# A change to a kernel

A Trainium2 kernel in raw Bass. Each change is traced through the code before it is run; then its result is given, and at the end why.

## The inputs

From the reference program:

~~~python
D_MODEL = 1024
BATCH = 1
SEQ = 512
DEPTH = 1
MEM_TOKENS = 256
D_FF = 2816
NORM_EPS = 1e-6
GDN_HEADS = 4
GDN_HEAD_DIM = 128
GDN_WIDTH = GDN_HEADS * GDN_HEAD_DIM
GDN_CONV = 4
GDN_CHUNK = 64
MOBA_HEADS = 4
MOBA_HEAD_DIM = 64
MOBA_WIDTH = MOBA_HEADS * MOBA_HEAD_DIM
MOBA_BLOCK = 256
MOBA_TOPK = 3
MOBA_Q_BLOCK = 128
MEM_HEADS = 4
MEM_HEAD_DIM = 64
MEM_WIDTH = MEM_HEADS * MEM_HEAD_DIM
D_MIX = GDN_WIDTH + MOBA_WIDTH + MEM_WIDTH
IN_SPLITS = (GDN_WIDTH, GDN_WIDTH, GDN_WIDTH, GDN_WIDTH, GDN_HEADS, GDN_HEADS,
             MOBA_WIDTH, MOBA_WIDTH, MOBA_WIDTH, MEM_WIDTH)
kernel_name = "hymba_gdn_moba_macaron_layer"
_drawn_inputs = setup_inputs
def setup_inputs(seed: int = 0) -> dict:
    key = jax.random.key(seed)
    ks = jax.random.split(key, 24)
    f32 = jnp.float32
    L = DEPTH
    d_in = sum(IN_SPLITS)
    def dense(k, fan_in, fan_out):
        return jax.random.normal(k, (L, fan_in, fan_out), f32) * fan_in ** -0.5
    def gain(k, n):
        return 1.0 + 0.02 * jax.random.normal(k, (L, n), f32)
    dt = jnp.exp(jax.random.uniform(ks[8], (L, GDN_HEADS), f32, math.log(1e-3), math.log(1e-1)))
    return {
        "x": jax.random.normal(ks[0], (BATCH, SEQ, D_MODEL), f32),
        "mem": jax.random.normal(ks[1], (BATCH, MEM_TOKENS, D_MODEL), f32),
        "ffn1_norm": gain(ks[2], D_MODEL),
        "ffn1_w_gate": dense(ks[3], D_MODEL, D_FF),
        "ffn1_w_up": dense(ks[4], D_MODEL, D_FF),
        "ffn1_w_down": dense(ks[5], D_FF, D_MODEL),
        "mix_norm": gain(ks[6], D_MODEL),
        "w_in": dense(ks[7], D_MODEL, d_in),
        "gdn_conv_w": jax.random.normal(ks[9], (L, GDN_CONV, 3 * GDN_WIDTH), f32) * GDN_CONV ** -0.5,
        "gdn_a_log": jnp.log(jax.random.uniform(ks[10], (L, GDN_HEADS), f32, 1.0, 16.0)),
        "gdn_dt_bias": dt + jnp.log(-jnp.expm1(-dt)),
        "gdn_out_norm": gain(ks[11], GDN_HEAD_DIM),
        "moba_q_norm": gain(ks[12], MOBA_HEAD_DIM),
        "moba_k_norm": gain(ks[13], MOBA_HEAD_DIM),
        "mem_norm": gain(ks[14], D_MODEL),
        "w_mem_kv": dense(ks[15], D_MODEL, 2 * MEM_WIDTH),
        "mem_q_norm": gain(ks[16], MEM_HEAD_DIM),
        "mem_k_norm": gain(ks[17], MEM_HEAD_DIM),
        "w_out": dense(ks[18], D_MIX, D_MODEL),
        "ffn2_norm": gain(ks[19], D_MODEL),
        "ffn2_w_gate": dense(ks[20], D_MODEL, D_FF),
        "ffn2_w_up": dense(ks[21], D_MODEL, D_FF),
        "ffn2_w_down": dense(ks[22], D_FF, D_MODEL),
    }
def setup_inputs(seed=0):
    import zlib
    import numpy as np
    out = dict(_drawn_inputs(seed))
    spreads = {}
    factors = {'ffn1_norm': 5.773,
     'mix_norm': 4.022,
     'gdn_out_norm': 20.352,
     'moba_q_norm': 196.241,
     'moba_k_norm': 144.86,
     'mem_norm': 32.981,
     'mem_q_norm': 27.458,
     'mem_k_norm': 33.616,
     'ffn2_norm': 34.517}
    for name, (base, spread) in spreads.items():
        noise = np.random.default_rng([zlib.crc32(name.encode()), seed]).standard_normal(out[name].shape)
        drawn = base * np.exp(spread * noise) if base else spread * noise
        out[name] = __import__('jax').numpy.asarray(drawn.astype(out[name].dtype))
    for name, factor in factors.items():
        out[name] = (out[name] * factor).astype(out[name].dtype)
    return out
~~~

## The kernel

This version passes the check below. Parts that the changes do not touch are left out, as marked.

~~~python
from contextlib import ExitStack
import concourse.bass as bass
from concourse import mybir
F32 = mybir.dt.float32
F32R = mybir.dt.float32r
ALU = mybir.AluOpType
ACT = mybir.ActivationFunctionType
AX = mybir.AxisListType
P = 128
T = 512
NC_ = T // P
D = 1024
KD = D // P
M = 256
MC = M // P
FG = 2816 // 256
H = 4
DH = 64
EPS = 1e-6
SCALE = DH ** -0.5
LEVELS = 7
SLOPES = [2.0 ** (-8.0 * (h + 1) / H) for h in range(H)]
U_FFN = [2, 2 + 3 * FG + 12 + 4]
U_IN = 2 + 3 * FG
U_OUT = U_IN + 12
UNITS = U_FFN[1] + 3 * FG
RAW = 2
RING = 3
EARLY = 4
C_ID, C_UP, C_ONE, C_NEG, C_LEV = 0, P, 2 * P, 3 * P, 4 * P
C_REL = C_LEV + LEVELS * P
C_SEL = C_REL + T
C_N = C_SEL + 2
S_G1, S_GM, S_G2, S_GMEM = 0, KD, 2 * KD, 3 * KD
S_CONV = 4 * KD
S_OG = S_CONV + 12 * 4
S_MQ, S_MK, S_CQ, S_CK = S_OG + 1, S_OG + 2, S_OG + 3, S_OG + 4
S_ALOG = S_OG + 5
S_DT = S_ALOG + H
S_N = S_DT + H
def build(nc, stream, x_in, mem_in, ab_in, small_in, const_in, out):
    with ExitStack() as ctx:
        arena_bytes = 208 * 1024
        arena = ctx.enter_context(nc.sbuf_tensor("arena", [P, (arena_bytes - 600) // 4], F32))
        base = (nc.sbuf_base - arena_bytes + 600 + 255) // 256 * 256
        cursor = [base]
        def place(name, shape, dt=F32, at=None):
            size = 4
            for n in shape[1:]:
                size *= n
            if at is None:
                at = cursor[0]
                cursor[0] += (size + 31) // 32 * 32
            return nc.alloc_sbuf_tensor_at(name, shape, dt, offset=at), at, at + (size + 31) // 32 * 32
        def sem(name):
            return ctx.enter_context(nc.semaphore(name))
        x, _, _ = place("x", [P, KD, T])
        ahi, a_hi0, _ = place("ahi", [P, KD, T], F32R)
        alo, a_lo0, _ = place("alo", [P, KD, T], F32R)
        raw, _, _ = place("raw", [P, RAW, 2048])
        whi, whi_at, _ = place("whi", [P, RING, 2048], F32R)
        wlo, wlo_at, _ = place("wlo", [P, RING, 2048], F32R)
        rbc, _, _ = place("rbc", [P, T])
        cst, _, _ = place("cst", [P, C_N])
        small, _, _ = place("small", [P, S_N])
        abr, _, _ = place("abr", [P, KD, 8])
        abhi, _, _ = place("abhi", [P, KD, 8], F32R)
        ablo, _, _ = place("ablo", [P, KD, 8], F32R)
        rtm, _, _ = place("rtm", [P, 3, NC_])
        rmem, _, _ = place("rmem", [P, 2, MC])
        msq_, _, _ = place("stat_mean", [P, 48])
        root, _, _ = place("stat_root", [P, 48])
        newt, _, _ = place("stat_newton", [P, 48])
        inv0, _, _ = place("stat_inv", [P, 48])
        rqk, _, _ = place("rqk", [P, 8, NC_])
        ratt, _, _ = place("ratt", [P, 6, NC_, 2])
        rmk, _, _ = place("rmk", [P, 2, MC, 2])
        gain_qk, _, _ = place("gain_qk", [P, 2])
        gates, _, _ = place("gates", [P, 16, 16])
        rowmax, _, _ = place("rowmax", [P, 4])
        negmax, _, _ = place("negmax", [P, 4])
        rowsum, _, _ = place("rowsum", [P, 2, 2 * H])
        rowinv, _, _ = place("rowinv", [P, 2 * H])
        cursor[0] = (cursor[0] + 255) // 256 * 256
        mid = cursor[0]
        qkv, _, _ = place("qkv", [P, 12, T])
        z, z_at, _ = place("z", [P, H, T])
        mq, _, _ = place("mq", [P, 2, T])
        mk, _, _ = place("mk", [P, 2, T])
        cq, _, _ = place("cq", [P, 2, T])
        mv, _, _ = place("mv", [P, NC_, M])
        ck, _, _ = place("ck", [P, 2, M])
        cv, _, _ = place("cv", [P, MC, M])
        kt, kt_at, _ = place("kt", [P, NC_, H, P])
        pt, pt_at, _ = place("pt", [P, NC_, H, P])
        xt, xt_at, _ = place("xt", [P, NC_, H, P])
        dec, dec_at, _ = place("dec", [P, H, P])
        at_, _, _ = place("at", [P, 2, H, P])
        top = cursor[0]
        assert top <= base + arena_bytes - 600, (top, base + arena_bytes)
        cin, _, nxt = place("cin", [P, 2, T + 4], at=kt_at)
        cout, _, _ = place("cout", [P, 2, T], at=nxt)
        sqk, _, _ = place("sqk", [P, 4, T], at=xt_at)
        sqa, _, _ = place("sqa", [P, 4, T], at=z_at)
# ... lines 105 to 111 left out
        sc, _, nxt = place("sc", [P, 2, T], at=a_hi0)
        ptr, _, _ = place("ptr", [P, 2, NC_, P], at=nxt)
        rsb, _, nxt = place("rsb", [P, H, P], at=a_lo0)
        vsb, _, nxt = place("vsb", [P, H, P], at=nxt)
        state, _, _ = place("state", [P, 2, H, P], at=nxt)
        yt, _, _ = place("yt", [P, 4, T], at=a_lo0 + 4 * T * 4)
        gbuf, _, nxt = place("gbuf", [P, 2, T], at=mid)
        hhi, _, nxt = place("hhi", [P, 4, T], F32R, at=nxt)
        hlo, _, nxt = place("hlo", [P, 4, T], F32R, at=nxt)
        sqx, _, _ = place("sqx", [P, KD, T], at=z_at)
        memx, _, nxt = place("memx", [P, KD, M], at=kt_at)
        memhi, _, nxt = place("memhi", [P, KD, M], F32R, at=nxt)
        memlo, _, nxt = place("memlo", [P, KD, M], F32R, at=nxt)
        memsq, _, _ = place("memsq", [P, KD, M], at=xt_at)
        msum, _, nxt2 = place("msum", [P, M], at=pt_at + 1024)
        mksq, _, _ = place("mksq", [P, 2, M], at=nxt2)
        ahi2, _, _ = place("ahi2", [P, KD, T], F32R, at=kt_at)
        alo2, _, _ = place("alo2", [P, KD, T], F32R, at=z_at)
        sqx2, _, _ = place("sqx2", [P, KD, T], at=mid + 2 * T * 4)
        x_hi, x_lo, x_sq = (ahi, ahi, ahi2), (alo, alo, alo2), (sqx, sqx, sqx2)
        yn, _, _ = place("yn", [P, T], at=dec_at)
        abt, _, _ = place("abt", [8, T], at=dec_at)
        assert nxt <= top
        psum = [ctx.enter_context(nc.psum_tensor(f"bank{i}", [P, T], F32)) for i in range(8)]
# ... lines 136 to 144 left out
        def col(c):
            return small[:, c:c + 1]
        (G_A, G_B, G_NEG, G_EXP, G_LN, G_G, G_EB, G_BETA, G_GC, G_GL, G_GT, G_EG, G_EGL, G_ET,
         G_RKB, G_SR) = range(16)
        G_GK = G_LN
        G_IRK, G_LB = G_NEG, G_EXP
# ... lines 151 to 154 left out
        def gcol(n, h, c):
            return gates[:, n, h * NC_ + c:h * NC_ + c + 1]
        cst_in, masks_in, small_sem, ab_sem, out_done = (
            sem(n) for n in ("cst_in", "masks_in", "small_sem", "ab_sem", "out_done"))
        mem_sems = [sem(f"mem_in{i}") for i in range(4)]
        piece_in = [sem(f"piece_in{i}") for i in range(6)]
        piece_hi, piece_lo = sem("piece_hi"), sem("piece_lo")
        gain_ready, cv_raw = sem("gain_ready"), sem("cv_raw")
        x_sem = [sem(f"x_in{i}") for i in range(4)]
        raw_in = [sem(f"raw_in{i}") for i in range(RAW)]
        w_hi, w_lo, w_used = sem("w_hi"), sem("w_lo"), sem("w_used")
        cv_ready = sem("cv_ready")
        dve_chain = sem("dve_chain")
        ab_hi, ab_lo = sem("ab_hi"), sem("ab_lo")
        mem_hi, mem_lo, mem_sq, mem_sum, mem_stat = (
            sem(n) for n in ("mem_hi", "mem_lo", "mem_sq", "mem_sum", "mem_stat"))
        ck_ps, cv_ps, rm_ready = (sem(n) for n in ("ck_ps", "cv_ps", "rm_ready"))
        ck_raw, ck_sq, rmk_ready, ckbc_ps, ck_ready = (
            sem(n) for n in ("ck_raw", "ck_sq", "rmk_ready", "ckbc_ps", "ck_ready"))
        mean_ready, root_ready = sem("mean_ready"), sem("root_ready")
        a_hi, a_lo, sq_ready, stat_done = sem("a_hi"), sem("a_lo"), sem("sq_ready"), sem("stat_done")
        rtm_ready, rbc_ps, r_ready = sem("rtm_ready"), sem("rbc_ps"), sem("r_ready")
        gate_done, gate_scaled, silu_done, up_done = (
            sem(n) for n in ("gate_done", "gate_scaled", "silu_done", "up_done"))
# ... lines 179 to 193 left out
        sum_ready = sem("sum_ready")
# ... lines 195 to 205 left out
        LAST = LEVELS - 1
# ... lines 207 to 212 left out
        STAT_BANKS = [(6, 7), (4, 5), (4, 5)]
        PREP_BANKS = [(3, 4, 5, 6), (3, 4, 5, 6), (7, 2, 1, 0), (7, 4, 5, 6)]
        MK_BANKS = (3, 6)
        INV_BANKS = [((3, 4), (5, 6)), ((4, 5), (6, 7))]
# ... lines 217 to 220 left out
        NJ = len(jobs)
        JC = 2 * H
        block = ctx.enter_context(nc.Block())
        @block.sync
        def _(sp):
            sp.dma_start(small[:], small_in).then_inc(small_sem, 16)
            def part(u, c0, c1, done):
                sp.dma_start(raw[:, u % RAW, c0:c1], stream[u:u + 1, :, c0:c1].rearrange("o p n -> (o p) n")
                             ).then_inc(done, 16)
            for i in range(4):
                part(0, 512 * i, 512 * i + 512, piece_in[i] if i < 3 else raw_in[0])
                sp.dma_start(memx[:, 2 * i:2 * i + 2, :], mem_in[:, 2 * i:2 * i + 2, :]).then_inc(mem_sems[i], 16)
            part(1, 0, 1024, piece_in[3])
            part(1, 1024, 2048, raw_in[1])
            sp.wait_ge(w_lo, 1)
            for i in range(4):
                if i % 2 == 0:
                    part(2, 512 * i, 512 * i + 1024, piece_in[4] if i == 0 else raw_in[0])
                sp.dma_start(x[:, 2 * i:2 * i + 2, :], x_in[:, 2 * i:2 * i + 2, :]).then_inc(x_sem[i], 16)
            sp.wait_ge(w_lo, 2)
            part(3, 0, 1024, piece_in[5])
            part(3, 1024, 2048, raw_in[1])
            sp.dma_start(cst[:, 0:C_LEV], const_in[:, 0:C_LEV]).then_inc(cst_in, 16)
            sp.dma_start(cst[:, C_SEL:C_N], const_in[:, C_SEL:C_N]).then_inc(cst_in, 16)
            sp.dma_start(abr[:], ab_in).then_inc(ab_sem, 16)
            sp.dma_start(cst[:, C_LEV:C_SEL], const_in[:, C_LEV:C_SEL]).then_inc(masks_in, 16)
            with sp.Fori(2, UNITS // RAW) as i:
                for s in range(RAW):
                    sp.wait_ge(w_lo, RAW * i + (s + 1 - RAW))
                    sp.dma_start(raw[:, s, :], stream[bass.ds(i * RAW + s, 1), :, :].rearrange("o p n -> (o p) n")
                                 ).then_inc(raw_in[s], 16)
            for d in range(KD):
                sp.wait_ge(x_added, 2 * KD * FG - KD + d + 1)
                sp.dma_start(out[:, d, :], x[:, d, :]).then_inc(out_done, 16)
            sp.wait_ge(out_done, 16 * KD)
        @block.gpsimd
        def _(pool):
            period = RAW * RING
            MIX = U_IN // period * period + period
            MIX_END = (U_OUT + 2) // period * period + period
            def split(u, count):
                pool.wait_ge(w_hi, count + 1)
                nc.gpsimd.tensor_tensor(wlo[:, u % RING, :], raw[:, u % RAW, :],
                                        whi[:, u % RING, :].bitcast(F32), ALU.subtract).then_inc(w_lo, 1)
            pool.wait_ge(w_lo, EARLY)
            for s in range(EARLY, period):
                split(s, s)
            with pool.Fori(1, MIX // period) as i:
# ... lines 269 to 302 left out
        def _(act):
            A = nc.scalar
# ... lines 305 to 311 left out
            def sqrt(n, width):
                act.wait_ge(mean_ready, n + 1)
                A.activation(root[:, 0:width], msq_[:, 0:width], ACT.Sqrt).then_inc(root_ready, 1)
            def x_parts(stage, gain, ready, unit=None):
# ... lines 316 to 318 left out
                    ready(d)
                    x_high(stage, gain, d)
                    x_square(stage, d)
            act.wait_ge(small_sem, 16)
            A.activation(gain_qk[:, 0:1], col(S_MQ), ACT.Copy, scale=col(S_MK)).then_inc(gain_ready, 1)
            A.activation(gain_qk[:, 1:2], col(S_CQ), ACT.Copy, scale=col(S_CK)).then_inc(gain_ready, 1)
            def part_hi(u, c0, c1, landed, count, done):
                act.wait_ge(landed, count)
                A.activation(whi[:, u % RING, c0:c1], raw[:, u % RAW, c0:c1], ACT.Copy).then_inc(done, 1)
            for i in range(4):
                if i < 3:
                    part_hi(0, 512 * i, 512 * i + 512, piece_in[i], 16, piece_hi)
                else:
                    part_hi(0, 1536, 2048, raw_in[0], 16, w_hi)
                act.wait_ge(mem_sems[i], 16)
                for k in (2 * i, 2 * i + 1):
                    A.activation(memhi[:, k, :], memx[:, k, :], ACT.Copy, scale=col(S_GMEM + k)).then_inc(mem_hi, 1)
            part_hi(1, 0, 1024, piece_in[3], 16, piece_hi)
            part_hi(1, 1024, 2048, raw_in[1], 16, w_hi)
            def x_high(stage, gain, d):
                A.activation(x_hi[stage][:, d, :], x[:, d, :], ACT.Copy, scale=col(gain + d)).then_inc(a_hi, 1)
            def x_square(stage, d):
                A.activation(x_sq[stage][:, d, :], x[:, d, :], ACT.Square).then_inc(sq_ready, 1)
            for d in range(KD):
                if d == 0:
                    part_hi(2, 0, 1024, piece_in[4], 16, piece_hi)
                if d == 4:
                    part_hi(2, 1024, 2048, raw_in[0], 32, w_hi)
                act.wait_ge(x_sem[d // 2], 16)
                x_high(0, S_G1, d)
                if d == 5:
                    act.wait_ge(cv_ps, MC)
                    for c in range(MC):
                        A.activation(cv[:, c, :], psum[6 + c][:, 0:M], ACT.Copy).then_inc(cv_raw, 1)
            for d in range(4):
                x_square(0, d)
            act.wait_ge(w_used, 1)
            part_hi(3, 0, 1024, piece_in[5], 16, piece_hi)
            part_hi(3, 1024, 2048, raw_in[1], 32, w_hi)
            for d in range(4, KD):
                x_square(0, d)
            weight_hi(4)
            sqrt(0, NC_)
            act.wait_ge(ck_ps, 1)
            for j in range(2):
                A.activation(ck[:, j, :], psum[4 + j][:, 0:M], ACT.Copy).then_inc(ck_raw, 1)
                A.activation(mksq[:, j, :], psum[4 + j][:, 0:M], ACT.Square).then_inc(ck_sq, 1)
            A.activation(memsq[:, :, :], memx[:, :, :], ACT.Square).then_inc(mem_sq, 1)
            act.wait_ge(ab_sem, 16)
            A.activation(abhi[:], abr[:], ACT.Copy).then_inc(ab_hi, 1)
            def ffn_last(f, units):
                n0, u0 = 2 * FG * f, U_FFN[f]
                i = FG - 1
                for a in range(2):
                    act.wait_ge(gate_scaled, 2 * i + (n0 + a + 1))
                    A.activation(gbuf[:, a, :], gbuf[:, a, :], ACT.Silu).then_inc(silu_done, 1)
                act.wait_ge(w_used, 3 * i + (u0 - 1))
                for a in range(2):
                    act.wait_ge(h_done, 2 * i + (n0 + a + 1))
# ... lines 378 to 557 left out
        def _(dve):
            V = nc.vector
            links = [0]
            def link(ins):
                links[0] += 1
                ins.then_inc(dve_chain, 1)
                dve.wait_ge(dve_chain, links[0])
            def mean(n, src, dst, scale):
                V.tensor_scalar(dst, src, scale, EPS, ALU.mult, ALU.add).then_inc(mean_ready, 1)
                dve.wait_ge(mean_ready, n + 1)
# ... lines 568 to 575 left out
            def x_low(stage, gain, d):
                dve.wait_ge(a_hi, KD * stage + d + 1)
                V.scalar_tensor_tensor(out=x_lo[stage][:, d, :], in0=x[:, d, :], scalar=col(gain + d),
                                       in1=x_hi[stage][:, d, :].bitcast(F32), op0=ALU.mult,
                                       op1=ALU.subtract).then_inc(a_lo, 1)
            def sum_tiles(sq, done):
                link(V.tensor_tensor(sq[:, 0:4, :], sq[:, 0:4, :], sq[:, 4:8, :], ALU.add))
                link(V.tensor_tensor(sq[:, 0:2, :], sq[:, 0:2, :], sq[:, 2:4, :], ALU.add))
                V.tensor_tensor(sq[:, 0, :], sq[:, 0, :], sq[:, 1, :], ALU.add).then_inc(done, 1)
            def x_stat(stage, n):
                if stage == 0:
                    dve.wait_ge(sq_ready, 4)
                    link(V.tensor_tensor(sqx[:, 0:2, :], sqx[:, 0:2, :], sqx[:, 2:4, :], ALU.add))
                    part_lo(3, 0, 1024, piece_hi, 6, piece_lo)
                    part_lo(3, 1024, 2048, w_hi, 4, w_lo)
                    dve.wait_ge(sq_ready, KD)
                    link(V.tensor_tensor(sqx[:, 4:6, :], sqx[:, 4:6, :], sqx[:, 6:8, :], ALU.add))
                    link(V.tensor_tensor(sqx[:, 0:2, :], sqx[:, 0:2, :], sqx[:, 4:6, :], ALU.add))
                    V.tensor_tensor(sqx[:, 0, :], sqx[:, 0, :], sqx[:, 1, :], ALU.add).then_inc(sum_ready, 1)
                else:
                    dve.wait_ge(sq_ready, KD * (stage + 1))
                    sum_tiles(x_sq[stage], sum_ready)
                dve.wait_ge(stat_done, stage + 1)
                mean(n, psum[STAT_BANKS[stage][0]][:, 0:NC_], msq_[:, 0:NC_], 1.0 / D)
                rsqrt(n, NC_, rtm[:, stage, :], rtm_ready)
                if stage == 1:
                    dve.wait_ge(rtm_ready, 2)
                    mem_norms()
                dve.wait_ge(rbc_ps, stage + 1)
                V.tensor_copy(rbc[:], psum[STAT_BANKS[stage][1]][:]).then_inc(r_ready, 1)
                dve.wait_ge(r_ready, stage + 1)
            dve.wait_ge(small_sem, 16)
            dve.wait_ge(gain_ready, 2)
            def part_lo(u, c0, c1, split, count, done):
                dve.wait_ge(split, count)
                V.tensor_tensor(wlo[:, u % RING, c0:c1], raw[:, u % RAW, c0:c1],
                                whi[:, u % RING, c0:c1].bitcast(F32), ALU.subtract).then_inc(done, 1)
            for i in range(4):
                if i < 3:
                    part_lo(0, 512 * i, 512 * i + 512, piece_hi, i + 1, piece_lo)
                else:
                    part_lo(0, 1536, 2048, w_hi, 1, w_lo)
                for k in (2 * i, 2 * i + 1):
                    dve.wait_ge(mem_hi, k + 1)
                    V.scalar_tensor_tensor(out=memlo[:, k, :], in0=memx[:, k, :], scalar=col(S_GMEM + k),
                                           in1=memhi[:, k, :].bitcast(F32), op0=ALU.mult,
                                           op1=ALU.subtract).then_inc(mem_lo, 1)
            part_lo(1, 0, 1024, piece_hi, 4, piece_lo)
            part_lo(1, 1024, 2048, w_hi, 2, w_lo)
            for d in range(KD):
                if d == 0:
                    part_lo(2, 0, 1024, piece_hi, 5, piece_lo)
                if d == 4:
                    part_lo(2, 1024, 2048, w_hi, 3, w_lo)
                x_low(0, S_G1, d)
            def mem_sums():
                dve.wait_ge(mem_sq, 1)
                link(V.tensor_tensor(memsq[:, 0:4, :], memsq[:, 0:4, :], memsq[:, 4:8, :], ALU.add))
                link(V.tensor_tensor(memsq[:, 0:2, :], memsq[:, 0:2, :], memsq[:, 2:4, :], ALU.add))
                V.tensor_tensor(msum[:, :], memsq[:, 0, :], memsq[:, 1, :], ALU.add).then_inc(mem_sum, 1)
            def mem_norms():
                dve.wait_ge(mem_stat, 1)
# ... lines 638 to 948 left out
        def _(pe):
            E = nc.tensor
            def split_product(dst, w, act_, n, last, flip=False, used=0):
                terms = ((w[0], act_[0]), (w[0], act_[1]), (w[1], act_[0]))
                if flip:
                    terms = tuple((b, a) for a, b in terms)
                for i, (a, b) in enumerate(terms):
                    ins = E.matmul(dst, a, b, start=(n == 0 and i == 0), stop=(n == last and i == 2))
                    if used and i == 0:
                        ins.then_inc(w_used, int(used))
                return ins
            def wparts(u, k, c0, n, width):
                return wslice(whi, u, k, c0, n, width), wslice(wlo, u, k, c0, n, width)
            def x_stats(stage):
                pe.wait_ge(sum_ready, stage + 1)
                for c in range(NC_):
                    i = E.matmul(psum[STAT_BANKS[stage][0]][:, c:c + 1], x_sq[stage][:, 0, c * P:(c + 1) * P], ones[:, 0:1],
                                 start=True, stop=True)
                    if c == 0:
                        i.then_inc(w_used, 1)
                i.then_inc(stat_done, 1)
            def spread(bank, c0, column):
                return E.matmul(psum[bank][:, c0:c0 + P], column, ident, start=True, stop=True)
            def spread_pair(bank, c0, two, used=False):
                for e in range(2):
                    i = E.matmul(psum[bank][e * DH:(e + 1) * DH, c0:c0 + P], two[:, e:e + 1].broadcast_to([P, DH]),
# ... lines 975 to 977 left out
                return i
            def x_spread(stage):
                pe.wait_ge(rtm_ready, stage + 1)
                for c in range(NC_):
                    i = spread(STAT_BANKS[stage][1], c * P, rtm[:, stage, c:c + 1].broadcast_to([P, P]))
                i.then_inc(rbc_ps, 1)
            for k in range(KD):
                if k == 6:
                    pe.wait_ge(w_lo, 1)
                elif k % 2 == 0:
                    pe.wait_ge(piece_lo, k // 2 + 1)
                pe.wait_ge(mem_lo, k + 1)
                for j in range(2):
                    i = split_product(psum[4 + j][:, 0:M], wparts(0, k, j * P, P, 256),
                                      (memhi[:, k, :], memlo[:, k, :]), k, KD - 1)
                    if k == KD - 1:
                        i.then_inc(ck_ps, 1)
            for k in range(KD):
                if k == 0:
                    pe.wait_ge(piece_lo, 4)
                if k == 4:
                    pe.wait_ge(w_lo, 2)
                for c in range(MC):
                    i = split_product(psum[6 + c][:, 0:M], wparts(1, k, 0, M, 256),
                                      (memhi[:, k, c * P:(c + 1) * P], memlo[:, k, c * P:(c + 1) * P]),
                                      k, KD - 1, flip=True, used=c == 0 and k == 0)
                    if k == KD - 1:
                        i.then_inc(cv_ps, 1)
            def mem_stats():
                pe.wait_ge(mem_sum, 1)
                pe.wait_ge(ck_sq, 2)
                for c in range(MC):
                    E.matmul(psum[7][:, c:c + 1], msum[:, c * P:(c + 1) * P], ones[:, 0:1], start=True, stop=True)
                for j in range(2):
                    for c in range(MC):
                        n = 4 + 2 * (j * MC + c)
                        i = E.matmul(psum[7][:, n:n + 2], mksq[:, j, c * P:(c + 1) * P], headsel,
                                     start=True, stop=True)
                i.then_inc(mem_stat, 1)
# ... lines 1017 to 1030 left out
            def down(u, b, free):
                for d in range(KD):
                    if d >= 4:
                        pe.wait_ge(x_added, free + (d - 3))
                    for k in range(2):
                        i = split_product(psum[4 + d % 4][:], wparts(u, k, d * P, P, D),
                                          (hhi[:, 2 * b + k, :], hlo[:, 2 * b + k, :]), k, 1,
                                          used=d == 0 and k == 0)
                    i.then_inc(down_done, 1)
            def first_pair(u, piece, bank, done):
                for k in range(KD):
                    if k == 0:
                        pe.wait_ge(piece_lo, piece)
                    if k == 4:
                        pe.wait_ge(w_lo, u + 1)
                    if u == U_FFN[0]:
                        pe.wait_ge(a_lo, k + 1)
                    for a in range(2):
                        i = split_product(psum[bank + a][:], wparts(u, k, a * P, P, 256),
                                          (ahi[:, k, :], alo[:, k, :]), k, KD - 1,
                                          used=u == U_FFN[0] and k == 0 and a == 0)
                        if k == KD - 1:
                            i.then_inc(done, 1)
                    if u > U_FFN[0] and k == 4:
                        pe.wait_ge(cv_raw, MC)
                        x_stats(0)
                    if u > U_FFN[0] and k == 6:
                        x_spread(0)
            def ffn(f, stage):
                n0, u0, d0 = 2 * FG * f, U_FFN[f], KD * FG * f
                if f == 0:
                    first_pair(u0, 5, 0, gate_done)
                    pe.wait_ge(cst_in, 32)
                    first_pair(u0 + 1, 6, 2, up_done)
                    pe.wait_ge(ck_raw, 2)
                    pe.wait_ge(ck_sq, 2)
                else:
                    pe.wait_ge(w_lo, u0 + 1)
                    for k in range(KD):
                        pe.wait_ge(a_lo, KD * stage + k + 1)
                        i = split_product(psum[0][:], wparts(u0, k, 0, P, 256),
                                          (x_hi[stage][:, k, :], x_lo[stage][:, k, :]), k, KD - 1,
                                          used=k == 0)
                    i.then_inc(gate_done, 1)
                    up_tile(u0, 1, 1, gate_done, stage=stage)
                    pe.wait_ge(w_lo, u0 + 2)
# ... lines 1077 to 1080 left out
                with pe.Fori(0, FG // 2) as j:
                    for b in range(2):
                        v = u0 + 2 + 3 * b
                        pe.wait_ge(w_lo, 6 * j + (v + 1))
                        for a in range(2):
                            up_tile(v, a, a, gate_done, (gate_scaled, 4 * j + (n0 + 2 * b + a + 1)), a == 0, stage)
                        pe.wait_ge(w_lo, 6 * j + (v + 2))
                        for a in range(2):
                            up_tile(v + 1, a, 2 + a, up_done, (h_done, 4 * j + (n0 + 2 * b + a + 1)), a == 0,
                                    stage)
                        pe.wait_ge(w_lo, 6 * j + (v + 3))
                        pe.wait_ge(h_lo, 4 * j + (n0 + 2 * b + 2))
                        pe.wait_ge(gate_scaled, 4 * j + (n0 + 2 * b + 4))
                        down(v + 2, b, 2 * KD * j + (d0 + KD * b))
                pe.wait_ge(w_lo, u0 + 3 * FG)
                pe.wait_ge(h_lo, n0 + 2 * FG)
                pe.wait_ge(x_added, d0 + KD * (FG - 1))
                down(u0 + 3 * FG - 1, 0, d0 + KD * (FG - 1))
            ffn(0, 0)
            def in_tile(q, n, a):
                if q >= 4:
                    pe.wait_ge(p_evac, q - 3 if q < 19 else q - 2)
                up_tile(U_IN + n, a, in_bank(q), p_done, used=n >= 2 and a == 0)
            def mv_tile(c):
# ... lines 1105 to 1431 left out
def columns(w, start, n):
    return w[:, start:start + n].reshape(KD, P, n).transpose(1, 0, 2).reshape(P, KD * n)
def kernel(**inputs):
# ... lines 1435 to 1438 left out
    def ffn_units(g, u, d):
        def down(i):
            return d[256 * i:256 * (i + 1)].reshape(2, P, D).transpose(1, 0, 2).reshape(P, 2 * D)
        units = [columns(g, 0, 256), columns(u, 0, 256)]
        for i in range(1, FG):
            units += [columns(g, 256 * i, 256), columns(u, 256 * i, 256), down(i - 1)]
        return units + [down(FG - 1)]
    w_in, w_out, w_kv = a["w_in"][0], a["w_out"][0], a["w_mem_kv"][0]
    starts = [256 * i for i in range(6)] + [2056, 2312, 2824, 2568] + [1536, 1792]
    units = [columns(w_kv, 0, 256), columns(w_kv, 256, 256)]
    units += ffn_units(a["ffn1_w_gate"][0], a["ffn1_w_up"][0], a["ffn1_w_down"][0])
    units += [columns(w_in, s, 256) for s in starts]
    units += [columns(w_out, 256 * i, 256) for i in range(4)]
    units += ffn_units(a["ffn2_w_gate"][0], a["ffn2_w_up"][0], a["ffn2_w_down"][0])
    def per_partition(v):
        return v.reshape(-1, P).T
    small = np.concatenate(
        [per_partition(a[n][0]) for n in ("ffn1_norm", "mix_norm", "ffn2_norm", "mem_norm")]
        + [a["gdn_conv_w"][0].reshape(4, 12, P).transpose(2, 1, 0).reshape(P, 48), a["gdn_out_norm"][0][:, None]]
        + [np.concatenate([a[n][0]] * 2)[:, None] for n in ("moba_q_norm", "moba_k_norm", "mem_q_norm", "mem_k_norm")]
        + [np.broadcast_to(a[n], (P, H)) for n in ("gdn_a_log", "gdn_dt_bias")], axis=1)
# ... lines 1460 to 1469 left out
    args = [nc.dram_tensor(k, v.shape, F32, kind="ExternalInput").ap() for k, v in arrays.items()]
    args.append(nc.dram_tensor("out", (P, KD, T), F32, kind="ExternalOutput").ap())
# ... lines 1472 to 1475 left out
~~~

## The check

Each version is built for the chip and then run in the instruction-level simulator with its race detector on. The run must end, and the outputs must be finite and agree with the reference within bounds. A version can fail by a data race, a semaphore race, a deadlock, NaN or inf, wrong values, a read of memory that it has not written, or a refusal by the build. The simulator fills memory that was never written with NaN and refuses most reads of bytes that still belong to an earlier tile. The race detector takes semaphore waits and drains, with what follows from them, as order. Queue order serves between TensorE's matmuls and transposes, except in the row-tile case below; on another engine it does not order a compute instruction's write after an earlier compute instruction's read, whatever the distance. It also counts as data races, when nothing orders them, two engines on one PSUM bank and 32-partition quadrant, reads included; two matmuls from different row tiles of one tiling mode into one bank and quadrant; and two Pool instructions in which different Q7 cores both read or both write the same 16 partitions, the cores being counted from each operand's start partition. A wait on an engine's compute instruction covers its earlier compute instructions. Most reads of SBUF or PSUM bytes last written under another tensor's name are refused, padding included.

## Change 1, to the kernel above

~~~diff
--- before.py
+++ after.py
@@ -21,6 +21,8 @@
 LEVELS = 7
 SLOPES = [2.0 ** (-8.0 * (h + 1) / H) for h in range(H)]
 U_FFN = [2, 2 + 3 * FG + 12 + 4]
+U_FIRST, U_MEM = 0, 2
+PIECES = [0, 1, 2, 4, 6, 8]
 U_IN = 2 + 3 * FG
 U_OUT = U_IN + 12
 UNITS = U_FFN[1] + 3 * FG
@@ -87,7 +89,7 @@
         z, z_at, _ = place("z", [P, H, T])
         mq, _, _ = place("mq", [P, 2, T])
         mk, _, _ = place("mk", [P, 2, T])
-        cq, _, _ = place("cq", [P, 2, T])
+        cq, cq_at, _ = place("cq", [P, 2, T])
         mv, _, _ = place("mv", [P, NC_, M])
         ck, _, _ = place("ck", [P, 2, M])
         cv, _, _ = place("cv", [P, MC, M])
@@ -117,14 +119,16 @@
         yt, _, _ = place("yt", [P, 4, T], at=a_lo0 + 4 * T * 4)
         gbuf, _, nxt = place("gbuf", [P, 2, T], at=mid)
         hhi, _, nxt = place("hhi", [P, 4, T], F32R, at=nxt)
-        hlo, _, nxt = place("hlo", [P, 4, T], F32R, at=nxt)
+        hlo, _, nxt2 = place("hlo", [P, 4, T], F32R, at=nxt)
         sqx, _, _ = place("sqx", [P, KD, T], at=z_at)
         memx, _, nxt = place("memx", [P, KD, M], at=kt_at)
         memhi, _, nxt = place("memhi", [P, KD, M], F32R, at=nxt)
         memlo, _, nxt = place("memlo", [P, KD, M], F32R, at=nxt)
-        memsq, _, _ = place("memsq", [P, KD, M], at=xt_at)
-        msum, _, nxt2 = place("msum", [P, M], at=pt_at + 1024)
-        mksq, _, _ = place("mksq", [P, 2, M], at=nxt2)
+        memsq, _, _ = place("memsq", [P, KD, M], at=cq_at)
+        warm, _, _ = place("warm", [P, T], F32R, at=mid)
+        msum, _, nxt2 = place("msum", [P, M], at=nxt2)
+        mksq, _, nxt2 = place("mksq", [P, 2, M], at=nxt2)
+        assert nxt2 <= z_at
         ahi2, _, _ = place("ahi2", [P, KD, T], F32R, at=kt_at)
         alo2, _, _ = place("alo2", [P, KD, T], F32R, at=z_at)
         sqx2, _, _ = place("sqx2", [P, KD, T], at=mid + 2 * T * 4)
@@ -156,11 +160,13 @@
             return gates[:, n, h * NC_ + c:h * NC_ + c + 1]
         cst_in, masks_in, small_sem, ab_sem, out_done = (
             sem(n) for n in ("cst_in", "masks_in", "small_sem", "ab_sem", "out_done"))
-        mem_sems = [sem(f"mem_in{i}") for i in range(4)]
-        piece_in = [sem(f"piece_in{i}") for i in range(6)]
+        mem_sems = [sem(f"mem_in{i}") for i in range(2)]
+        w0_in = [sem(f"w0_in{i}") for i in range(4)]
+        half_in = [sem(f"half_in{i}") for i in range(3)]
+        warm_ready = sem("warm_ready")
         piece_hi, piece_lo = sem("piece_hi"), sem("piece_lo")
         gain_ready, cv_raw = sem("gain_ready"), sem("cv_raw")
-        x_sem = [sem(f"x_in{i}") for i in range(4)]
+        x_sem = [sem(f"x_in{i}") for i in range(5)]
         raw_in = [sem(f"raw_in{i}") for i in range(RAW)]
         w_hi, w_lo, w_used = sem("w_hi"), sem("w_lo"), sem("w_used")
         cv_ready = sem("cv_ready")
@@ -223,25 +229,27 @@
         block = ctx.enter_context(nc.Block())
         @block.sync
         def _(sp):
-            sp.dma_start(small[:], small_in).then_inc(small_sem, 16)
             def part(u, c0, c1, done):
                 sp.dma_start(raw[:, u % RAW, c0:c1], stream[u:u + 1, :, c0:c1].rearrange("o p n -> (o p) n")
                              ).then_inc(done, 16)
-            for i in range(4):
-                part(0, 512 * i, 512 * i + 512, piece_in[i] if i < 3 else raw_in[0])
-                sp.dma_start(memx[:, 2 * i:2 * i + 2, :], mem_in[:, 2 * i:2 * i + 2, :]).then_inc(mem_sems[i], 16)
-            part(1, 0, 1024, piece_in[3])
+            for i in range(5):
+                k0, k1 = PIECES[i], PIECES[i + 1]
+                part(0, 256 * k0, 256 * k1, w0_in[i] if i < 4 else raw_in[0])
+                sp.dma_start(x[:, k0:k1, :], x_in[:, k0:k1, :]).then_inc(x_sem[i], 16)
+                if i == 0:
+                    sp.dma_start(small[:], small_in).then_inc(small_sem, 16)
+            part(1, 0, 1024, half_in[0])
             part(1, 1024, 2048, raw_in[1])
+            for i in range(2):
+                sp.dma_start(memx[:, 4 * i:4 * i + 4, :], mem_in[:, 4 * i:4 * i + 4, :]).then_inc(mem_sems[i], 16)
             sp.wait_ge(w_lo, 1)
-            for i in range(4):
-                if i % 2 == 0:
-                    part(2, 512 * i, 512 * i + 1024, piece_in[4] if i == 0 else raw_in[0])
-                sp.dma_start(x[:, 2 * i:2 * i + 2, :], x_in[:, 2 * i:2 * i + 2, :]).then_inc(x_sem[i], 16)
-            sp.wait_ge(w_lo, 2)
-            part(3, 0, 1024, piece_in[5])
-            part(3, 1024, 2048, raw_in[1])
+            part(2, 0, 1024, half_in[1])
+            part(2, 1024, 2048, raw_in[0])
             sp.dma_start(cst[:, 0:C_LEV], const_in[:, 0:C_LEV]).then_inc(cst_in, 16)
             sp.dma_start(cst[:, C_SEL:C_N], const_in[:, C_SEL:C_N]).then_inc(cst_in, 16)
+            sp.wait_ge(w_lo, 2)
+            part(3, 0, 1024, half_in[2])
+            part(3, 1024, 2048, raw_in[1])
             sp.dma_start(abr[:], ab_in).then_inc(ab_sem, 16)
             sp.dma_start(cst[:, C_LEV:C_SEL], const_in[:, C_LEV:C_SEL]).then_inc(masks_in, 16)
             with sp.Fori(2, UNITS // RAW) as i:
@@ -262,6 +270,7 @@
                 pool.wait_ge(w_hi, count + 1)
                 nc.gpsimd.tensor_tensor(wlo[:, u % RING, :], raw[:, u % RAW, :],
                                         whi[:, u % RING, :].bitcast(F32), ALU.subtract).then_inc(w_lo, 1)
+            nc.gpsimd.memset(warm[:].bitcast(F32), 0.0).then_inc(warm_ready, 1)
             pool.wait_ge(w_lo, EARLY)
             for s in range(EARLY, period):
                 split(s, s)
@@ -319,53 +328,51 @@
                     ready(d)
                     x_high(stage, gain, d)
                     x_square(stage, d)
-            act.wait_ge(small_sem, 16)
-            A.activation(gain_qk[:, 0:1], col(S_MQ), ACT.Copy, scale=col(S_MK)).then_inc(gain_ready, 1)
-            A.activation(gain_qk[:, 1:2], col(S_CQ), ACT.Copy, scale=col(S_CK)).then_inc(gain_ready, 1)
             def part_hi(u, c0, c1, landed, count, done):
                 act.wait_ge(landed, count)
                 A.activation(whi[:, u % RING, c0:c1], raw[:, u % RAW, c0:c1], ACT.Copy).then_inc(done, 1)
-            for i in range(4):
-                if i < 3:
-                    part_hi(0, 512 * i, 512 * i + 512, piece_in[i], 16, piece_hi)
-                else:
-                    part_hi(0, 1536, 2048, raw_in[0], 16, w_hi)
-                act.wait_ge(mem_sems[i], 16)
-                for k in (2 * i, 2 * i + 1):
-                    A.activation(memhi[:, k, :], memx[:, k, :], ACT.Copy, scale=col(S_GMEM + k)).then_inc(mem_hi, 1)
-            part_hi(1, 0, 1024, piece_in[3], 16, piece_hi)
-            part_hi(1, 1024, 2048, raw_in[1], 16, w_hi)
             def x_high(stage, gain, d):
                 A.activation(x_hi[stage][:, d, :], x[:, d, :], ACT.Copy, scale=col(gain + d)).then_inc(a_hi, 1)
             def x_square(stage, d):
                 A.activation(x_sq[stage][:, d, :], x[:, d, :], ACT.Square).then_inc(sq_ready, 1)
+            for i in range(5):
+                k0, k1 = PIECES[i], PIECES[i + 1]
+                if i < 4:
+                    part_hi(0, 256 * k0, 256 * k1, w0_in[i], 16, piece_hi)
+                else:
+                    part_hi(0, 256 * k0, 256 * k1, raw_in[0], 16, w_hi)
+                if i == 0:
+                    act.wait_ge(small_sem, 16)
+                act.wait_ge(x_sem[i], 16)
+                for d in range(k0, k1):
+                    x_high(0, S_G1, d)
+            part_hi(1, 0, 1024, half_in[0], 16, piece_hi)
+            part_hi(1, 1024, 2048, raw_in[1], 16, w_hi)
+            A.activation(gain_qk[:, 0:1], col(S_MQ), ACT.Copy, scale=col(S_MK)).then_inc(gain_ready, 1)
+            A.activation(gain_qk[:, 1:2], col(S_CQ), ACT.Copy, scale=col(S_CK)).then_inc(gain_ready, 1)
             for d in range(KD):
-                if d == 0:
-                    part_hi(2, 0, 1024, piece_in[4], 16, piece_hi)
-                if d == 4:
-                    part_hi(2, 1024, 2048, raw_in[0], 32, w_hi)
-                act.wait_ge(x_sem[d // 2], 16)
-                x_high(0, S_G1, d)
-                if d == 5:
-                    act.wait_ge(cv_ps, MC)
-                    for c in range(MC):
-                        A.activation(cv[:, c, :], psum[6 + c][:, 0:M], ACT.Copy).then_inc(cv_raw, 1)
-            for d in range(4):
                 x_square(0, d)
+            for i in range(2):
+                act.wait_ge(mem_sems[i], 16)
+                for k in range(4 * i, 4 * i + 4):
+                    A.activation(memhi[:, k, :], memx[:, k, :], ACT.Copy, scale=col(S_GMEM + k)).then_inc(mem_hi, 1)
+            part_hi(2, 0, 1024, half_in[1], 16, piece_hi)
+            part_hi(2, 1024, 2048, raw_in[0], 32, w_hi)
             act.wait_ge(w_used, 1)
-            part_hi(3, 0, 1024, piece_in[5], 16, piece_hi)
+            part_hi(3, 0, 1024, half_in[2], 16, piece_hi)
             part_hi(3, 1024, 2048, raw_in[1], 32, w_hi)
-            for d in range(4, KD):
-                x_square(0, d)
+            A.activation(memsq[:, :, :], memx[:, :, :], ACT.Square).then_inc(mem_sq, 1)
+            act.wait_ge(ab_sem, 16)
+            A.activation(abhi[:], abr[:], ACT.Copy).then_inc(ab_hi, 1)
+            sqrt(0, NC_)
             weight_hi(4)
-            sqrt(0, NC_)
             act.wait_ge(ck_ps, 1)
             for j in range(2):
                 A.activation(ck[:, j, :], psum[4 + j][:, 0:M], ACT.Copy).then_inc(ck_raw, 1)
                 A.activation(mksq[:, j, :], psum[4 + j][:, 0:M], ACT.Square).then_inc(ck_sq, 1)
-            A.activation(memsq[:, :, :], memx[:, :, :], ACT.Square).then_inc(mem_sq, 1)
-            act.wait_ge(ab_sem, 16)
-            A.activation(abhi[:], abr[:], ACT.Copy).then_inc(ab_hi, 1)
+            act.wait_ge(cv_ps, MC)
+            for c in range(MC):
+                A.activation(cv[:, c, :], psum[6 + c][:, 0:M], ACT.Copy).then_inc(cv_raw, 1)
             def ffn_last(f, units):
                 n0, u0 = 2 * FG * f, U_FFN[f]
                 i = FG - 1
@@ -583,51 +590,48 @@
                 link(V.tensor_tensor(sq[:, 0:2, :], sq[:, 0:2, :], sq[:, 2:4, :], ALU.add))
                 V.tensor_tensor(sq[:, 0, :], sq[:, 0, :], sq[:, 1, :], ALU.add).then_inc(done, 1)
             def x_stat(stage, n):
+                dve.wait_ge(sq_ready, KD * (stage + 1))
+                sum_tiles(x_sq[stage], sum_ready)
                 if stage == 0:
-                    dve.wait_ge(sq_ready, 4)
-                    link(V.tensor_tensor(sqx[:, 0:2, :], sqx[:, 0:2, :], sqx[:, 2:4, :], ALU.add))
-                    part_lo(3, 0, 1024, piece_hi, 6, piece_lo)
-                    part_lo(3, 1024, 2048, w_hi, 4, w_lo)
-                    dve.wait_ge(sq_ready, KD)
-                    link(V.tensor_tensor(sqx[:, 4:6, :], sqx[:, 4:6, :], sqx[:, 6:8, :], ALU.add))
-                    link(V.tensor_tensor(sqx[:, 0:2, :], sqx[:, 0:2, :], sqx[:, 4:6, :], ALU.add))
-                    V.tensor_tensor(sqx[:, 0, :], sqx[:, 0, :], sqx[:, 1, :], ALU.add).then_inc(sum_ready, 1)
-                else:
-                    dve.wait_ge(sq_ready, KD * (stage + 1))
-                    sum_tiles(x_sq[stage], sum_ready)
+                    mem_low(4, 8)
+                    part_lo(2, 0, 1024, piece_hi, 6, piece_lo)
+                    part_lo(2, 1024, 2048, w_hi, 3, w_lo)
                 dve.wait_ge(stat_done, stage + 1)
                 mean(n, psum[STAT_BANKS[stage][0]][:, 0:NC_], msq_[:, 0:NC_], 1.0 / D)
                 rsqrt(n, NC_, rtm[:, stage, :], rtm_ready)
                 if stage == 1:
                     dve.wait_ge(rtm_ready, 2)
                     mem_norms()
+                if stage == 0:
+                    part_lo(3, 0, 1024, piece_hi, 7, piece_lo)
+                    part_lo(3, 1024, 2048, w_hi, 4, w_lo)
                 dve.wait_ge(rbc_ps, stage + 1)
                 V.tensor_copy(rbc[:], psum[STAT_BANKS[stage][1]][:]).then_inc(r_ready, 1)
                 dve.wait_ge(r_ready, stage + 1)
-            dve.wait_ge(small_sem, 16)
-            dve.wait_ge(gain_ready, 2)
             def part_lo(u, c0, c1, split, count, done):
                 dve.wait_ge(split, count)
                 V.tensor_tensor(wlo[:, u % RING, c0:c1], raw[:, u % RAW, c0:c1],
                                 whi[:, u % RING, c0:c1].bitcast(F32), ALU.subtract).then_inc(done, 1)
-            for i in range(4):
-                if i < 3:
-                    part_lo(0, 512 * i, 512 * i + 512, piece_hi, i + 1, piece_lo)
-                else:
-                    part_lo(0, 1536, 2048, w_hi, 1, w_lo)
-                for k in (2 * i, 2 * i + 1):
+            def mem_low(k0, k1):
+                for k in range(k0, k1):
                     dve.wait_ge(mem_hi, k + 1)
                     V.scalar_tensor_tensor(out=memlo[:, k, :], in0=memx[:, k, :], scalar=col(S_GMEM + k),
                                            in1=memhi[:, k, :].bitcast(F32), op0=ALU.mult,
                                            op1=ALU.subtract).then_inc(mem_lo, 1)
-            part_lo(1, 0, 1024, piece_hi, 4, piece_lo)
+            for i in range(5):
+                k0, k1 = PIECES[i], PIECES[i + 1]
+                if i < 4:
+                    part_lo(0, 256 * k0, 256 * k1, piece_hi, i + 1, piece_lo)
+                else:
+                    part_lo(0, 256 * k0, 256 * k1, w_hi, 1, w_lo)
+                if i == 0:
+                    dve.wait_ge(small_sem, 16)
+                for d in range(k0, k1):
+                    x_low(0, S_G1, d)
+            part_lo(1, 0, 1024, piece_hi, 5, piece_lo)
             part_lo(1, 1024, 2048, w_hi, 2, w_lo)
-            for d in range(KD):
-                if d == 0:
-                    part_lo(2, 0, 1024, piece_hi, 5, piece_lo)
-                if d == 4:
-                    part_lo(2, 1024, 2048, w_hi, 3, w_lo)
-                x_low(0, S_G1, d)
+            dve.wait_ge(gain_ready, 2)
+            mem_low(0, 4)
             def mem_sums():
                 dve.wait_ge(mem_sq, 1)
                 link(V.tensor_tensor(memsq[:, 0:4, :], memsq[:, 0:4, :], memsq[:, 4:8, :], ALU.add))
@@ -964,7 +968,7 @@
                 for c in range(NC_):
                     i = E.matmul(psum[STAT_BANKS[stage][0]][:, c:c + 1], x_sq[stage][:, 0, c * P:(c + 1) * P], ones[:, 0:1],
                                  start=True, stop=True)
-                    if c == 0:
+                    if c == 0 and stage > 0:
                         i.then_inc(w_used, 1)
                 i.then_inc(stat_done, 1)
             def spread(bank, c0, column):
@@ -981,28 +985,34 @@
                 for c in range(NC_):
                     i = spread(STAT_BANKS[stage][1], c * P, rtm[:, stage, c:c + 1].broadcast_to([P, P]))
                 i.then_inc(rbc_ps, 1)
-            for k in range(KD):
-                if k == 6:
-                    pe.wait_ge(w_lo, 1)
-                elif k % 2 == 0:
-                    pe.wait_ge(piece_lo, k // 2 + 1)
-                pe.wait_ge(mem_lo, k + 1)
-                for j in range(2):
-                    i = split_product(psum[4 + j][:, 0:M], wparts(0, k, j * P, P, 256),
-                                      (memhi[:, k, :], memlo[:, k, :]), k, KD - 1)
-                    if k == KD - 1:
-                        i.then_inc(ck_ps, 1)
-            for k in range(KD):
-                if k == 0:
-                    pe.wait_ge(piece_lo, 4)
-                if k == 4:
-                    pe.wait_ge(w_lo, 2)
-                for c in range(MC):
-                    i = split_product(psum[6 + c][:, 0:M], wparts(1, k, 0, M, 256),
-                                      (memhi[:, k, c * P:(c + 1) * P], memlo[:, k, c * P:(c + 1) * P]),
-                                      k, KD - 1, flip=True, used=c == 0 and k == 0)
-                    if k == KD - 1:
-                        i.then_inc(cv_ps, 1)
+            def mem_keys():
+                for k in range(KD):
+                    if k == 0:
+                        pe.wait_ge(piece_lo, 6)
+                    if k == 2:
+                        x_spread(0)
+                    if k == 4:
+                        pe.wait_ge(w_lo, U_MEM + 1)
+                    pe.wait_ge(mem_lo, k + 1)
+                    for j in range(2):
+                        i = split_product(psum[4 + j][:, 0:M], wparts(U_MEM, k, j * P, P, 256),
+                                          (memhi[:, k, :], memlo[:, k, :]), k, KD - 1, used=j == 0 and k == 0)
+                        if k == KD - 1:
+                            i.then_inc(ck_ps, 1)
+            def mem_values():
+                pe.wait_ge(mean_ready, 1)
+                pe.wait_ge(r_ready, 1)
+                for k in range(KD):
+                    if k == 0:
+                        pe.wait_ge(piece_lo, 7)
+                    if k == 4:
+                        pe.wait_ge(w_lo, U_MEM + 2)
+                    for c in range(MC):
+                        i = split_product(psum[6 + c][:, 0:M], wparts(U_MEM + 1, k, 0, M, 256),
+                                          (memhi[:, k, c * P:(c + 1) * P], memlo[:, k, c * P:(c + 1) * P]),
+                                          k, KD - 1, flip=True, used=c == 0 and k == 0)
+                        if k == KD - 1:
+                            i.then_inc(cv_ps, 1)
             def mem_stats():
                 pe.wait_ge(mem_sum, 1)
                 pe.wait_ge(ck_sq, 2)
@@ -1037,33 +1047,37 @@
                                           (hhi[:, 2 * b + k, :], hlo[:, 2 * b + k, :]), k, 1,
                                           used=d == 0 and k == 0)
                     i.then_inc(down_done, 1)
-            def first_pair(u, piece, bank, done):
+            def first_pair(u, bank, done):
                 for k in range(KD):
-                    if k == 0:
-                        pe.wait_ge(piece_lo, piece)
-                    if k == 4:
-                        pe.wait_ge(w_lo, u + 1)
-                    if u == U_FFN[0]:
+                    if u == U_FIRST:
+                        pe.wait_ge(a_hi, k + 1)
+                        if k in PIECES[:4]:
+                            pe.wait_ge(piece_lo, PIECES.index(k) + 1)
+                        if k == PIECES[4]:
+                            pe.wait_ge(w_lo, 1)
                         pe.wait_ge(a_lo, k + 1)
+                    elif k == 0:
+                        pe.wait_ge(piece_lo, 5)
+                    elif k == 4:
+                        pe.wait_ge(w_lo, 2)
                     for a in range(2):
                         i = split_product(psum[bank + a][:], wparts(u, k, a * P, P, 256),
                                           (ahi[:, k, :], alo[:, k, :]), k, KD - 1,
-                                          used=u == U_FFN[0] and k == 0 and a == 0)
+                                          used=u > U_FIRST and k == 0 and a == 0)
                         if k == KD - 1:
                             i.then_inc(done, 1)
-                    if u > U_FFN[0] and k == 4:
-                        pe.wait_ge(cv_raw, MC)
-                        x_stats(0)
-                    if u > U_FFN[0] and k == 6:
-                        x_spread(0)
             def ffn(f, stage):
                 n0, u0, d0 = 2 * FG * f, U_FFN[f], KD * FG * f
                 if f == 0:
-                    first_pair(u0, 5, 0, gate_done)
+                    pe.wait_ge(warm_ready, 1)
+                    for _ in range(10):
+                        E.matmul(psum[7][:], warm[:, 0:P], warm[:], start=True, stop=True)
+                    first_pair(U_FIRST, 0, gate_done)
+                    first_pair(U_FIRST + 1, 2, up_done)
                     pe.wait_ge(cst_in, 32)
-                    first_pair(u0 + 1, 6, 2, up_done)
-                    pe.wait_ge(ck_raw, 2)
-                    pe.wait_ge(ck_sq, 2)
+                    x_stats(0)
+                    mem_keys()
+                    mem_values()
                 else:
                     pe.wait_ge(w_lo, u0 + 1)
                     for k in range(KD):
@@ -1091,6 +1105,10 @@
                         pe.wait_ge(w_lo, 6 * j + (v + 3))
                         pe.wait_ge(h_lo, 4 * j + (n0 + 2 * b + 2))
                         pe.wait_ge(gate_scaled, 4 * j + (n0 + 2 * b + 4))
+                        if f == 0 and b == 0:
+                            pe.wait_ge(ck_raw, 2)
+                            pe.wait_ge(ck_sq, 2)
+                            pe.wait_ge(cv_raw, MC)
                         down(v + 2, b, 2 * KD * j + (d0 + KD * b))
                 pe.wait_ge(w_lo, u0 + 3 * FG)
                 pe.wait_ge(h_lo, n0 + 2 * FG)
@@ -1445,8 +1463,8 @@
         return units + [down(FG - 1)]
     w_in, w_out, w_kv = a["w_in"][0], a["w_out"][0], a["w_mem_kv"][0]
     starts = [256 * i for i in range(6)] + [2056, 2312, 2824, 2568] + [1536, 1792]
-    units = [columns(w_kv, 0, 256), columns(w_kv, 256, 256)]
-    units += ffn_units(a["ffn1_w_gate"][0], a["ffn1_w_up"][0], a["ffn1_w_down"][0])
+    first = ffn_units(a["ffn1_w_gate"][0], a["ffn1_w_up"][0], a["ffn1_w_down"][0])
+    units = first[:2] + [columns(w_kv, 0, 256), columns(w_kv, 256, 256)] + first[2:]
     units += [columns(w_in, s, 256) for s in starts]
     units += [columns(w_out, 256 * i, 256) for i in range(4)]
     units += ffn_units(a["ffn2_w_gate"][0], a["ffn2_w_up"][0], a["ffn2_w_down"][0])
~~~

### Trace

1. Hunks in order.
- Constants: `U_FIRST, U_MEM = 0, 2`, `PIECES = [0,1,2,4,6,8]`.
- Placement: `memsq` moves to `cq_at`, `msum` and `mksq` move behind `hlo`, and `warm` is new at `mid`.
- Semaphores: `mem_in` drops to 2 and `x_in` rises to 5. `w0_in` (4), `half_in` (3) and `warm_ready` replace `piece_in` (6). The net change is +1.
- SP: unit 0 and x interleaved, then unit 1, mem, units 2 and 3, with constants between.
- Pool: memset of `warm`.
- ACT: new order of splits, squares, mem highs, `memsq`, sqrt, then the `ck` and `cv` evacuations.
- DVE: `x_stat(0)` and the prologue reordered.
- PE: `x_stats(0)` gives no `w_used`. `mem_keys` and `mem_values` follow the first pair, ten warm matmuls go to bank 7, and new waits stand before `down`.
- Host: units 0,1 = gate/up and units 2,3 = kv.

2. Host order against use. `units = first[:2] + [kv, kv] + first[2:]`. The loop uses `v = u0 + 2 + 3*b` with u0 = 2, so v = 4 at b = 0. `first[2]` is gate columns 256..511, which lands at unit 4. The up unit is 5 and down(0) is 6, as `down(v + 2, ...)` expects. `mem_keys` reads unit 2 and `mem_values` unit 3. The mapping holds.

3. Pieces of unit 0. Piece i covers columns `256*k0:256*k1`, so k = {0}, {1}, {2,3}, {4,5}, {6,7}. PE waits `piece_lo` 1, 2, 3, 4 at k = 0, 1, 2, 4 and `w_lo` 1 at k = 6. DVE waits `piece_hi` i+1 and then `w_hi` 1. Unit 1's first half makes both piece counts 5, unit 2's makes 6 and unit 3's makes 7. Waits: `first_pair(1)` 5, DVE `part_lo(2)` 6, `mem_keys` 6, DVE `part_lo(3)` 7, `mem_values` 7. Second halves use `w_lo` 2, 3, 4. All agree.

4. Could a DMA semaphore be met by other increments? `raw_in[0]` receives 16 from unit 0's last piece. Unit 2's 16 is issued only after `sp.wait_ge(w_lo, 1)`, which follows ACT's wait for 16. `raw_in[1]` is the same with `w_lo` 2. Each `w0_in`, `half_in`, `x_in` and `mem_in` semaphore serves one DMA, and `cst_in` is waited at its full 32. SP's loop starts with i = 2, s = 0: `w_lo` 3, so unit 2's raw slot is free for unit 4. No ambiguity appears.

5. Slot reuse and `w_used`. Before: the cv product gave 1, the unit 2 pair 2, `x_stats(0)` 3. Now `first_pair(1)` gives 1, `mem_keys` 2, `mem_values` 3. ACT waits `w_used` 1 before writing unit 3 into slot 0. That increment comes after unit 0's last matmul on PE. DVE's write of wlo slot 0 waits `piece_hi` 7, behind that ACT wait. Later units see the same totals. The body of `weight_hi` is left out; its count for unit 4 would be met by the `mem_keys` increment if it keeps the value it had.

6. Does the start deadlock?
- ACT reaches `w_used` 1 after units 0, 1, x, squares, mem highs and unit 2. Unit 2's DMA needs `w_lo` 1, which DVE gives early. PE reaches `first_pair(1)` with `piece_lo` 5 and `a_lo` 8, needing no later ACT work.
- Unit 3's DMA needs `w_lo` 2, given before DVE waits `gain_ready`.
- DVE then does `mem_low(0,4)`, waits `sq_ready` 8, sums, does `mem_low(4,8)` and `part_lo(2)`, and waits `stat_done`. PE `x_stats(0)` needs `cst_in` and `sum_ready`, both issued by then.
- DVE's mean gives `mean_ready`. ACT's sqrt stands after part 3, `memsq` and `ab_sem`, all reachable, and before `weight_hi(4)`. Then `rtm_ready` frees `x_spread(0)` at k = 2 of `mem_keys`.
- DVE does unit 3's lows, then waits `rbc_ps`. PE gives it without unit 3. `mem_values` waits `r_ready` 1, which DVE gives next.
- ACT waits `ck_ps`, then `cv_ps`; PE needs nothing more from ACT there. No cycle.

7. PSUM banks. Warm writes bank 7, the first pairs 0–3, the statistics 6, the spread 7, keys 4/5, values 6/7. Can values collide with DVE reads? `pe.wait_ge(mean_ready, 1)` follows the read of bank 6 and `pe.wait_ge(r_ready, 1)` the copy of bank 7. Can `down` (banks 4–7) collide with ACT reading `ck` and `cv`? The first down is j = 0, b = 0, after `ck_raw` 2, `ck_sq` 2 and `cv_raw` 2. Later trips and the tail follow it on PE. The loop's gate tiles use banks 0/1 while ACT reads 6/7. `x_spread` goes to another bank than the open groups in 4/5, so it clears none of their written-bits, whose zero region the Trainium skill's PSUM page limits to the bank written.

8. Memory. `z` is 8192 bytes and `mq`, `mk` 4096 each, so `sqx` (16384) ends at `cq_at`. `memsq` is 8192 bytes, exactly `cq` + `mv`; it touches neither `ck` nor `sqx`. `hlo` ends at mid+20480, `msum` at 21504, `mksq` at 23552, and `z_at` = mid+24576, so the assert holds. `memhi` (pt) and `memlo` (xt) are thus no longer under `memsq` or `mksq` while `mem_values` still reads them. The new bytes lie in qkv, cq and mv. `mem_norms` waits `mem_stat`, which follows PE's reads of `msum` and `mksq`, and it comes before stage 1's `rbc`. The projection evacuation is left out.

9. `warm` occupies 2048 bytes under `gbuf`. Pool writes all of it and PE waits `warm_ready`. The gate results written to `gbuf` come after `gate_done`, a PE increment behind the warm matmuls, so write and read are ordered. Operands are 128 columns and 512 columns into one bank. The memset writes through `bitcast(F32)` and the matmul reads F32R; would the build object that no F32R-typed instruction produced it? The Trainium skill does not say. The value is zero and nothing printed refuses it; this stays a residual risk.

10. Removed waits. DVE's early `small_sem` wait is now inside i = 0, before `x_low`. ACT's is before `x_high`. DVE reads x only after `a_hi`, and memx only after `mem_hi`. DVE's later adds into x are behind `sq_ready` 8, so ACT's squares are done. `cv_raw` before `x_stats(0)` protected banks 6/7; that order is now reversed and step 7 covers it. The `link` waits are counted in Python, so one link fewer in stage 0 keeps every later number consistent.

11. Weighing. Counts, slots, banks and bytes close on printed lines. The riskiest new access is `mem_values` into banks 6/7 just read by DVE, closed by `pe.wait_ge(mean_ready, 1)` and `pe.wait_ge(r_ready, 1)`. What remains is the F32R typing of `warm` and the unseen code. The forecast is that the version passes.

Verdict before the run: it passes the check (chance of passing: 77 in 100).

### Result

The version failed with a data race.

~~~text
PsumBankConflict: PSUM bank conflict (core 0): Activation READ(bank5) and the earlier PE WRITE(bank5) both use PSUM bank 5, partitions 0-31, and nothing orders them: the earlier instruction is PE instruction #162 and engine Activation is only synchronized with PE instructions through #159.
Prior Instruction I-2683 :  PE Matmult out=[dt.float32@bank5_set:[[512, 128], [1, 256]]] in=[dt.float32r@memhi_112_set+1792:[[2048, 128], [1, 256]], dt.float32r@wlo_54_set+6016:[[6144, 128], [1, 128]]] start_tensor_calc=False stop_tensor_calc=True tile_size=(128, 128) tile_position=(0, 0)  update:S[ck_ps]++1
Current Instruction I-440 : ACT Activation out=[dt.float32@ck_82_set+256:[[512, 128], [1, 256]]] in=[dt.float32@bank5_set:[[512, 128], [1, 256]], 0, 1, 0] func=ActivationFunctionType.Copy  update:S[ck_raw]++1
~~~

## Trying a fix

The message sets ACT's Copy of bank 5 into `ck` (I-440, the `j = 1` trip) against PE #162, the stop matmul of the keys product at `k = 7`, `j = 1`, with ACT synchronized only through #159. Each `j` issues three matmuls and then increments `ck_ps`, so #159 ends `j = 0` and gives 1, while #162 gives 2. `act.wait_ge(ck_ps, 1)` therefore covers bank 4 alone. Before the change, `act.wait_ge(cv_ps, MC)` stood earlier on ACT and covered the whole keys product; the change moved it below the `ck` copies. A repair has to order both banks' last matmuls before the reads. Count 2 does that where the reads start, without holding them back for the values product. The other evacuation already waits `MC`, both of its increments.

~~~diff
--- before.py
+++ after.py
@@ -367,5 +367,5 @@
             sqrt(0, NC_)
             weight_hi(4)
-            act.wait_ge(ck_ps, 1)
+            act.wait_ge(ck_ps, 2)
             for j in range(2):
                 A.activation(ck[:, j, :], psum[4 + j][:, 0:M], ACT.Copy).then_inc(ck_raw, 1)
~~~

Count 2 is reached at #162, so the Copy and the Square of either bank follow its last write. PE needs nothing from ACT between the two increments, since unit 2 and all of `memhi` are already split, so the wait cannot deadlock. No space or other count changes. What remains is a second fault hidden by this early stop: the new places of `memsq`, `msum` and `mksq` against left-out accesses, or the counts in `weight_hi`. Chance of passing: 84 in 100.

The patched version passed the check.

The run confirms that waiting for both `ck_ps` increments closes the race; the patched version was not run on a chip. The patch cures the fault: ACT's reads of banks 4 and 5 now follow the last matmul of each. It gives up only ACT's reading of bank 4 while PE finishes bank 5, and keeps the rest of the change. The printed code shows no second place to mend, since the `cv` copies already wait for `MC`.

## Why change 1 failed

The check counts a PE write and an ACT read on one bank and quadrant as a race unless semaphore waits or drains order them, and a wait on `ck_ps` covers PE only through the increment it counts. The removed early wait on `cv_ps` had supplied that order. The hazard is real on a chip: the Trainium skill's PSUM page says such an overlap raises `PSUM_COLLISION`, and colliding readers mostly get wrong data.

The trace in hindsight. Step 6 wrote "ACT waits `ck_ps`, then `cv_ps`" and tested only for a cycle; it never set the waited value against the number of increments. Step 7 asked about bank collisions for the values and for `down`, but not for ACT's own reads of banks 4 and 5 against the key products. Step 10, on removed waits, listed `cv_raw` but left out `act.wait_ge(cv_ps, MC)` at `d == 5`.

The assumption was that any wait on `ck_ps` means the keys are finished. Running `for j in range(2)` at k = 7 by hand, beside the read `psum[4 + j][:, 0:M]` at j = 1, shows the gap. Step 11 named banks 6/7 as the riskiest access, and its claim that counts and banks close on printed lines was false for `ck_ps` and bank 5. The F32R doubt of step 9 did not decide the case; the patched version keeps `warm` unchanged and passes.

To carry over. When a change removes a wait or moves it later on an engine, recheck every access there that it had covered and that now comes without it. For each bank or buffer, see that a wait or drain still in front is met only after the last conflicting access on the other engine; where a loop makes several increments, find the one that follows that access.
